# A change to a kernel

A Trainium2 kernel in raw Bass. Each change is traced through the code before it is run; then its result is given, and at the end why.

## The inputs

From the reference program:

~~~python
D_MODEL = 1024
BATCH = 1
SEQ = 1024
DEPTH = 2
GLA_HEADS = 4
GLA_DK = 64
GLA_DV = 128
GLA_GATE_RANK = 16
GLA_TAU = 16.0
GLA_CHUNK = 64
MLA_HEADS = 4
MLA_NOPE = 128
MLA_ROPE = 64
MLA_V = 128
MLA_Q_RANK = 256
MLA_KV_RANK = 128
ROPE_THETA = 10000.0
ATTN_BLOCK = 128
D_GLA = GLA_HEADS * GLA_DV
D_MLA = MLA_HEADS * MLA_V
D_MIX = D_GLA + D_MLA
D_FF = 4 * D_MODEL
N_MOD = 6
RMS_EPS = 1e-6
IN_SIZES = (GLA_HEADS * GLA_DK, GLA_HEADS * GLA_DK, D_GLA, D_GLA, GLA_GATE_RANK,
            MLA_Q_RANK, MLA_KV_RANK, MLA_ROPE)
D_IN = sum(IN_SIZES)
DEPTH_2 = 1
HEAD_DIM = 64
D_ATTN = D_MODEL // 2
N_HEADS = D_ATTN // HEAD_DIM
DILATED_GROUPS = ((128, 1), (512, 4), (2048, 16))
N_GROUPS = len(DILATED_GROUPS)
N_QKV = 3 * N_GROUPS * N_HEADS * HEAD_DIM
D_HYENA = D_MODEL // 2
HYENA_ORDER = 2
FILTER_EMB = 33
FILTER_WIDTH = 64
DECAY_TARGET = 1e-2
FAST_DECAY_PCT = 0.3
SLOW_DECAY_PCT = 1.5
N_IN = N_QKV + D_ATTN + 3 * D_HYENA + D_HYENA + 2 * D_MODEL
LN_EPS = 1e-5
def setup_inputs(seed=0):
    out = dict(first_inputs(seed))
    for name, value in second_inputs(seed + 1).items():
        if name != "x":
            out[name + "_2"] = value
    return out
def setup_inputs(seed=0):
    import zlib
    import numpy as np
    out = dict(_drawn_inputs(seed))
    spreads = {}
    factors = {'gla_out_norm': 7.305,
     'q_a_norm': 8.0,
     'kv_a_norm': 8.0,
     'q_norm_nope': 8.0,
     'k_norm_nope': 8.0,
     'q_norm_rope': 8.0,
     'k_norm_rope': 8.0,
     'b_ada_2': 54.908,
     'b_in_2': 64.0,
     'conv_b_2': 64.0,
     'filt_freq_2': 13.216,
     'filt_bias_2': 25.211,
     'w_proj_attn_2': 10.452,
     'b_out_2': 64.0,
     'ln_b_2': 5.907,
     'filt_b2_2': 2.941,
     'filt_b3_2': 4.241}
    for name, (base, spread) in spreads.items():
        noise = np.random.default_rng([zlib.crc32(name.encode()), seed]).standard_normal(out[name].shape)
        drawn = base * np.exp(spread * noise) if base else spread * noise
        out[name] = __import__('jax').numpy.asarray(drawn.astype(out[name].dtype))
    for name, factor in factors.items():
        out[name] = (out[name] * factor).astype(out[name].dtype)
    return out
~~~

## The kernel

This version passes the check below. Parts that the changes do not touch are left out, as marked.

~~~python
import math
from contextlib import ExitStack
from dataclasses import dataclass
import numpy as np
import concourse.bass as bass
from concourse import mybir
from concourse.alu_op_type import AluOpType as ALU
F = mybir.dt.float32
R = mybir.dt.float32r
I32 = mybir.dt.int32
U8 = mybir.dt.uint8
ACT = mybir.ActivationFunctionType
AX = mybir.AxisListType
P = 128
HP = 64
S = 1024
HS = 512
# ... lines 18 to 28 left out
HALF = (slice(0, HS), slice(HS, S))
# ... lines 30 to 33 left out
    at = 0
# ... lines 35 to 59 left out
NVEC = vec_layout()
class Signal:
    every = []
    def __init__(self, sem):
        self.sem, self.n, self.at = sem, 0, {}
        Signal.every.append(self)
    def next(self, *event, by=1):
        self.n += by
        self.at[event] = self.n
        return self.sem, by
# ... lines 70 to 83 left out
def in_order(*parts):
    live = [[next(p), i, p] for i, p in enumerate(parts)]
    while live:
        first = min(live, key=lambda x: x[:2])
        first[0] = next(first[2], None)
        if first[0] is None:
            live.remove(first)
TILE = 11.3
FILTERS = 23.0
# ... lines 93 to 101 left out
def first_tile(at, step=2.4):
    return lambda k: at + step * k
def second_tile(at, step=2.4):
# ... lines 105 to 209 left out
def weight_places():
# ... lines 211 to 213 left out
    place, before, last = [], [], [None, None]
    n = 0
    for j, (key, _) in enumerate(WEIGHTS):
        if key in spare:
            place.append(spare[key])
            before.append(None)
        else:
            place.append(n % 2)
            before.append(last[n % 2])
# ... lines 223 to 225 left out
PLACE, BEFORE = weight_places()
class Memory:
    def __init__(self, nc, top):
        def sb(ctx, name, shape, dt=F):
            return ctx.enter_context(nc.sbuf_tensor(name, shape, dt))
        self.PS = top.enter_context(nc.psum_tensor("PS", [P, 8, HS], F))
        self.X = sb(top, "X", [P, 8, S])
# ... lines 233 to 242 stand in the diff
        self.mod = sb(top, "mod", [P, 120])
        self.mod1 = sb(top, "mod1", [P, 16])
        self.rstat = sb(top, "rstat", [P, 24])
        self.col = sb(top, "col", [P, 3])
        with ExitStack() as c:
            self.hst = sb(c, "hst", [P, S], R)
            self.wph = sb(c, "wph", [P, 2, 2, HS], R)
            self.wpl = sb(c, "wpl", [P, 2, 2, HS], R)
            with ExitStack() as c2:
                self.feat = sb(c2, "feat", [33, S])
                self.h12 = sb(c2, "h12", [P, HS])
# ... lines 254 to 272 left out
        with ExitStack() as mix:
            with ExitStack() as c:
                self.QK = sb(c, "QK", [P, 4, S])
                self.VT = sb(c, "VT", [P, 8, HS])
            self.wol = [sb(mix, "wol0", [P, 4, S], R), sb(mix, "wol1", [P, 4, S], R)]
# ... lines 278 to 281 left out
            with ExitStack() as c:
                hi, lo = sb(c, "hi1", [P, 8, S], R), sb(c, "lo1", [P, 8, S], R)
                self.norm1 = (hi, lo, self.QK, flat[:, 0:S])
                self.rang, self.rk = flat[:, S:S + HS], flat[:, S + HS:2 * S]
                self.rr = self.VT[:, 4:8, :]
                self.vf = sb(c, "vf", [P, 2, S])
                self.qd = sb(c, "qd", [P, S])
                self.kdT = sb(c, "kdT", [P, 7, P])
# ... lines 290 to 295 stand in the diff
                self.wkv = self.VT[:, 6:8, :].rearrange("p a b -> p (a b)")
                self.qp = sb(c, "qp", [P, 2, S])
                self.kp = sb(c, "kp", [P, S])
                self.rope = sb(c, "rope", [P, 2, S])
                self.pb = sb(c, "pb", [P, S + HS])
# ... lines 301 to 305 left out
                self.woh = sb(c, "woh", [P, 4, S], R)
                self.qx = [qx0, sb(c, "qx1", [P, S])]
            with ExitStack() as c:
                sb(c, "gap2", [P, 42, P * 2])
                self.wxh = sb(c, "wxh", [P, 3, S], R)
                self.wxl = sb(c, "wxl", [P, 3, S], R)
# ... lines 312 to 363 left out
def build(nc, D, out):
    Signal.every.clear()
    top = ExitStack()
    with top:
# ... lines 368 to 370 left out
        PS, X, raw, WH, WL, QK, VT = m.PS, m.X, m.raw, m.WH, m.WL, m.QK, m.VT
        ident, ones, vecs, mod, mod1 = m.ident, m.ones, m.vecs, m.mod, m.mod1
# ... lines 373 to 383 left out
        CONST, VECS = signal("const_loaded"), signal("vecs_loaded")
# ... lines 385 to 406 left out
        ML_PE, ML_ACT, ML_DVE = signal("mla_pe"), signal("mla_act"), signal("mla_dve")
# ... lines 408 to 419 left out
        CB_IN = [signal("spectrum_loaded_0"), signal("spectrum_loaded_1")]
        R_IN = [signal("gates_loaded_0"), signal("gates_loaded_1")]
        MG_PE, MG_ACT, MG_DVE = signal("merge_pe"), signal("merge_act"), signal("merge_dve")
# ... lines 423 to 429 stand in the diff
        def spare_norm_pe(pe):
            yield FIRST_BLOCKS - 0.8
            spare_pe(pe, 4, 2)
        def source(key):
            if key[0] == "wout":
                _, l, part, two = key
                return D["wout"][l, 2 * two:2 * two + 2, :, HS * part:HS * part + HS].rearrange("m p k -> p m k")
# ... lines 437 to 445 left out
        def table_low(j):
            key = WEIGHTS[j][0]
            src = D["dft"][1, key[1] * 4 + key[2]] if key[0] == "dft" else D["idft"][1, key[1]]
# ... lines 449 to 451 left out
        PLACES = [(WH[:, i, :], WL[:, i, :]) for i in range(2)] + [(m.wxh[:, i, :], m.wxl[:, i, :]) for i in range(3)]
# ... lines 453 to 469 left out
        def weights_sp(sp):
            for j, (key, _) in enumerate(WEIGHTS):
# ... lines 472 to 476 left out
                sp.dma_start(halves(to) if key[0] == "wout" else to, source(key)).then_inc(*W_RAW[j % 2].next(j, by=16))
                if is_table(j):
                    to, src = table_low(j)
# ... lines 480 to 482 left out
                    sp.dma_start(to[:, :], src).then_inc(*W_RAW[j % 2].next(j, by=16))
        def weights_act(act):
            for j in range(len(WEIGHTS)):
# ... lines 486 to 488 left out
                act.activation(PLACES[PLACE[j]][0], raw[:, j % 2, :], ACT.Copy).then_inc(*W_HI.next(j))
                if is_table(j):
                    act.activation(PLACES[PLACE[j]][1], table_low(j)[0][:, :], ACT.Copy).then_inc(*W_TABLE.next(j))
        def weights_dve(dve):
            for j in range(len(WEIGHTS)):
# ... lines 494 to 497 left out
                high, low = PLACES[PLACE[j]]
                dve.tensor_tensor(low, raw[:, j % 2, :], high.bitcast(F), ALU.subtract).then_inc(*W_LO.next(j))
        def weight_tile(j, k=8):
            return tuple(w.rearrange("p (k m) -> p k m", k=k) for w in PLACES[PLACE[j]])
        def ada_pool(pool):
            for k, (w, j, at) in enumerate(ADA):
# ... lines 504 to 510 left out
                if k == 104:
                    pool.wait_ge(*ADA_DOT[103])
                    pool.dma_start(m.cond[:, :], D["c_2"].partition_broadcast(P)).then_inc(*COND2_IN.next(0, by=16))
# ... lines 514 to 517 left out
                src = D["w_ada"][w, j] if w < 2 else D["w_ada_2"][j] if w == 2 else D["down_rows" if w == 3 else "out_rows"][j]
                pool.dma_start(m.adab[:, k % 2, :], src).then_inc(*ADA_IN[k % 2].next(k, by=16))
# ... lines 520 to 554 left out
        def gate_row_dve(dve, x):
            gate, ready, place, _, _, _ = gate_row(x)
            for hf in range(2):
# ... lines 558 to 561 left out
                for n in range(4):
                    dve.tensor_scalar(place[:, n * P:(n + 1) * P], ident, gate[:, 4 * hf + n:4 * hf + n + 1], None, ALU.mult).then_inc(
                        *GR_DVE.next("diagonal", x, hf))
        def gate_row_pe(pe, x):
            _, _, place, banks, _, _ = gate_row(x)
            for hf in range(2):
                yield gate_row_at(x) + 1.6 + 3.5 * hf
                pe.wait_ge(*GR_DVE["diagonal", x, hf])
                pe.matmul(bank[banks[hf]], ones[:, :], place, start=True, stop=True).then_inc(*GR_PE.next("row", x, hf))
        def gate_row_act(act, x):
            _, _, _, banks, to, free = gate_row(x)
            for hf in range(2):
# ... lines 574 to 576 left out
                act.activation(to[:, HALF[hf]], bank[banks[hf]], ACT.Copy).then_inc(*GR_ACT.next("row", x, hf))
        def setup_sp(sp):
            yield 0.0
            sp.dma_start(m.feat[:, :], D["feat"]).then_inc(*FE_FIRST.next(0, by=16))
            sp.dma_start(m.fw1[:, :], D["fw1"]).then_inc(*FE_FIRST.next(0, by=16))
            sp.dma_start(vecs[:, :], D["vecs"]).then_inc(*VECS.next(0, by=16))
            sp.dma_start(m.cond[:, :], D["c"].partition_broadcast(P)).then_inc(*COND_IN.next(0, by=16))
# ... lines 584 to 591 stand in the diff
            for nt in range(8):
                sp.dma_start(m.dec[:, nt, :], D["decay"][nt]).then_inc(*DEC_IN.next(0, by=16))
            for i in range(8):
                sp.dma_start(X[:, i, :], D["xT"][i * P:(i + 1) * P, :]).then_inc(*X_IN.next(0, by=16))
        def setup_pool(pool):
            yield 0.0
            pool.memset(m.ft[:, 0, :], 1.0).then_inc(*FE_POOL.next("ones"))
# ... lines 599 to 604 left out
        def feature_angle(dve, event, x, k, r):
            dve.wait_ge(*FE_DVE.now())
            for n, c in enumerate((C1, C2)):
# ... lines 608 to 611 left out
        def setup_dve(dve):
# ... lines 613 to 630 left out
            dve.wait_ge(*CONST[0])
            feature_low(dve, 1)
        def feature_low(dve, hf):
            rows = slice(64, P)
            dve.wait_ge(*FE_ACT["high", hf])
            dve.tensor_tensor(m.hst[rows, HALF[hf]], m.h3[rows, HALF[hf]], m.hst[rows, HALF[hf]].bitcast(F),
                              ALU.subtract).then_inc(*FE_DVE.next("low", hf))
# ... lines 638 to 641 left out
        def setup_weights_dve(dve):
            for cs in range(2):
# ... lines 644 to 646 left out
                for o in range(2):
                    dve.tensor_tensor(m.wpm[:, cs, o, :], m.w4[:, o, 0, :], m.w4[:, o, 1, :],
                                      ALU.subtract if cs else ALU.add).then_inc(*WPM.next("sum", cs, o))
            for cs in range(2):
                yield (21.5, 38.9)[cs]
                for o in range(2):
                    dve.wait_ge(*FE_ACT["weights", cs, o])
                    dve.tensor_tensor(m.wpl[:, cs, o, :], m.wpm[:, cs, o, :], m.wph[:, cs, o, :].bitcast(F),
                                      ALU.subtract).then_inc(*WPM.next("low", cs, o))
# ... lines 656 to 667 left out
        def setup_act(act):
# ... lines 669 to 673 left out
            for i in range(2):
                yield 12.0 + 7 * i
                act.wait_ge(*FE_DVE["angle", i])
                act.activation(m.h12[:, :], m.fred[:, 1, 0:HS], ACT.Sin, bias=0.0).then_inc(*FE_ACT.next(i))
            for hf in range(2):
# ... lines 679 to 682 left out
                act.activation(m.hst[:, HALF[hf]], m.h3[:, HALF[hf]], ACT.Copy).then_inc(*FE_ACT.next("high", hf))
        def setup_weights_act(act):
            for cs in range(2):
                yield (14.0, 22.5)[cs]
                for o in range(2):
                    act.wait_ge(*WPM["sum", cs, o])
                    act.activation(m.wph[:, cs, o, :], m.wpm[:, cs, o, :], ACT.Copy).then_inc(*FE_ACT.next("weights", cs, o))
        def setup_pe(pe):
            yield 0.0
            early = m.ft[:, 0, :]
            rows = [slice(0, 64), slice(64, P)]
            pe.wait_ge(*FE_POOL["ones"])
            spare_pe(pe, 7, 1, early)
            pe.wait_ge(*FE_FIRST[0])
            for hf in range(2):
                mm = pe.matmul(PS[rows[hf], 0, :], m.fw1[:, :], m.feat[:, HALF[hf]], start=True, stop=True)
            mm.then_inc(*FE_PE.next(0))
            spare_pe(pe, 7, 4, early)
            yield 13.0
            pe.wait_ge(*FE_IN[0])
            pe.wait_ge(*FE_ACT[0])
            for hf in range(2):
                mm = pe.matmul(PS[rows[hf], 1, :], m.fw2[rows[hf], :], m.h12[rows[hf], :], start=True, stop=True)
            mm.then_inc(*FE_PE.next(1))
            spare_pe(pe, 7, 4, early)
            yield 20.5
            pe.wait_ge(*FE_ACT[1])
            for hf in range(2):
                pe.matmul(bank[2 + hf], m.fw3[rows[hf], :], m.h12[rows[hf], :], start=True, stop=True).then_inc(
                    *FE_PE.next(2, hf))
            spare_pe(pe, 7, 4, early)
# ... lines 714 to 716 left out
        def filters_pe(pe):
            for cs, nt, at in FILTER_TICKS:
                yield FILTERS + 12 + at
                par, n4 = nt // 4, nt % 4
                if cs == 0 and nt == 0:
                    pe.wait_ge(*CONST[0])
                    pe.wait_ge(*W4_IN[0])
                    pe.wait_ge(*FE_ACT[2, 0])
                    for o in range(2):
                        pe.matmul(PS[0:1, o, :], m.h3[R64, 0:1], m.w4[R64, o, 0, :], start=True,
                                  stop=True).then_inc(*FI_PE.next("middle", o))
                if cs == 0 and nt in (0, 2):
                    pe.wait_ge(*FE_DVE["low", nt // 2])
                for o in range(2):
                    if nt == 0:
                        pe.wait_ge(*WPM["low", cs, o])
                    if nt > 1 or cs:
                        pe.wait_ge(*FI_DVE["value", (cs, nt - 2, o) if nt > 1 else (0, 6 + nt, o)])
                    tokens = slice(par + 256 * n4, par + 256 * n4 + 255, 2)
                    pe.matmul(filter_bank(nt, o), m.hst[:, tokens], m.wph[:, cs, o, :], start=True, stop=False)
                    pe.matmul(filter_bank(nt, o), m.hst[:, tokens], m.wpl[:, cs, o, :], start=False, stop=True).then_inc(
                        *FI_PE.next(cs, nt, o))
        def filters_dve(dve):
            for cs, nt, at in FILTER_TICKS:
# ... lines 741 to 743 left out
                for o in range(2):
                    s = (2 * nt + o) % 4
                    dve.wait_ge(*FI_PE[cs, nt, o])
                    if 16 * cs + 2 * nt + o > 3:
                        was = (cs, nt - 2, o) if nt > 1 else (0, nt + 6, o)
                        dve.wait_ge(*FI_ACT["high", was])
# ... lines 750 to 782 left out
        def filter_spectra_pe(pe):
            for cs in range(2):
                for mt in range(4):
                    j = TILE_OF["dft", cs, mt][0]
                    wh, wl = weight_tile(j)
                    for nt in range(8):
                        yield filter_tick(cs, mt, nt)
                        par = nt // 4
                        if mt == 0:
                            pe.wait_ge(*FI_DVE["low", (cs, nt, 0)])
                            pe.wait_ge(*FI_POOL["low", (cs, nt, 1)])
                        if nt == 0:
                            pe.wait_ge(*W_TABLE[j])
                        if nt % 4 == 0 and (cs or mt):
                            was = (cs, mt - 1) if mt else (0, 3)
                            pe.wait_ge(*(FI_DVE["sum", was, 1] if par else FI_ACT["even", was, 1]))
                        for w, r in ((wh, m.hh), (wh, m.hl), (wl, m.hh)):
                            for o in range(2):
                                mm = pe.matmul(bank[2 * o + par], w[:, nt, :], r[:, nt, o, :],
                                               start=nt % 4 == 0 and w is wh and r is m.hh,
                                               stop=nt % 4 == 3 and w is wl)
                        if cs == 0 and mt == 3 or nt in (3, 7):
                            mm.then_inc(*W_MM.next(j, nt))
                            W_MM.at[j,] = W_MM.n
# ... lines 807 to 873 left out
        FIRST_SUMS = FILTERS + 93.5
        FIRST_ROOTS = FILTERS + 94.5
        FIRST_BLOCKS = filter_tick(1, 3, 7) + 4.8
        def first_norm_pe(pe):
# ... lines 878 to 882 left out
        def first_norm_act(act):
# ... lines 884 to 954 left out
        def half_norm_pe(pe, l, part):
# ... lines 956 to 1004 left out
        def half_norm_act(act, l, part):
# ... lines 1006 to 1040 left out
        def gemm_by_halves_pe(pe, j, at, hi, lo, b, free, step=1.4):
# ... lines 1042 to 1053 left out
        def gemm_pe(pe, j, at, hi, lo, b, first, free, step=1.4):
# ... lines 1055 to 1091 left out
        def win_first_pe(pe, l):
# ... lines 1093 to 1101 left out
        def win_pe(pe, l):
# ... lines 1103 to 1119 left out
        def win_act(act, l):
# ... lines 1121 to 1186 left out
        def rope_act(act):
            for hf in range(2):
                for x in range(2):
                    yield rope_at(hf) + 6 + 0.5 * x
                    act.wait_ge(*RO_DVE["angle", hf, 1])
                    act.activation(m.rr[:, 2 * hf + x, :], m.rr[:, 2 * hf + x, :], ACT.Sin, bias=0.0).then_inc(
                        *RO_ACT.next(hf, x))
# ... lines 1194 to 1196 left out
        def mixer_table(act, l):
# ... lines 1198 to 1376 left out
        def gla_levels_pe(pe, l):
            for pr in range(2):
                q, k = QK[:, 2 * pr, :], QK[:, 2 * pr + 1, :]
                before = None
                for lv in [7] + list(range(7)):
                    lhs, rhs = (k, q) if lv == 7 else (LEVEL[:, lv % 2, :],) * 2
                    for g4 in range(2):
# ... lines 1384 to 1393 left out
                        for x in range(4):
                            c = slice((4 * g4 + x) * P, (4 * g4 + x + 1) * P)
                            for hd in range(2):
                                rows = slice(64 * hd, 64 * hd + 64)
# ... lines 1398 to 1422 left out
        def gla_outputs_pe(pe, l):
            for pr in range(2):
# ... lines 1425 to 1445 left out
                for u in range(4):
# ... lines 1447 to 1449 left out
                    pe.matmul(bank[2 if u % 2 else 7], ones[:, :], X[:, u % 2, HALF[0]], start=True, stop=True).then_inc(
                        *GL_PE.next("norm", l, 4 * pr + u))
        def gla_exponents_dve(dve, l):
            for pr in range(2):
                for u in range(4):
                    hd, hf = divmod(u, 2)
                    a1, a2 = X[:, u % 2, HALF[0]], X[:, u % 2, HALF[1]]
                    yield unit_norm_at(l, pr) + ((5.8, 6.5, 14.8, 17.4) if pr else (5.8, 8.4, 14.8, 19.2))[u]
                    dve.wait_ge(*GL_ACT["spread", l, 4 * pr + u])
                    dve.scalar_tensor_tensor(out=a1, in0=m.vf[:, hd, HALF[hf]], scalar=0.0, in1=a1, op0=ALU.min,
                                             op1=ALU.subtract).then_inc(*DVE_OWN.next())
                    dve.wait_ge(*DVE_OWN.now())
                    dve.scalar_tensor_tensor(out=a2, in0=a2, scalar=-0.5, in1=a1, op0=ALU.mult, op1=ALU.add).then_inc(
# ... lines 1463 to 1479 left out
        def gla_outputs_act(act, l):
            for pr in range(2):
                for hd in range(2):
                    for g4 in range(2):
                        yield out_at(l, pr) + 4.4 * (2 * hd + g4) + 3.7
                        act.wait_ge(*GL_PE["out", l, pr, hd, g4])
                        act.activation(QK[:, 2 * pr + hd, HALF[g4]], bank[2 if g4 else 7], ACT.Copy).then_inc(
                            *GL_ACT.next("out", l, pr, hd, g4))
        def gla_squares_act(act, l):
            for pr in range(2):
                for u in range(4):
                    hd, hf = divmod(u, 2)
                    a1 = X[:, u % 2, HALF[0]]
# ... lines 1493 to 1498 left out
                    act.activation(a1, QK[:, 2 * pr + hd, HALF[hf]], ACT.Square, bias=0.0).then_inc(
                        *GL_ACT.next("square", l, 4 * pr + u))
        def gla_spread_act(act, l):
            for pr in range(2):
                for u in range(4):
                    hd, hf = divmod(u, 2)
                    a1, a2 = X[:, u % 2, HALF[0]], X[:, u % 2, HALF[1]]
# ... lines 1506 to 1508 left out
                    act.activation(a1, m.vf[:, hd, HALF[hf]], ACT.Abs, bias=0.0).then_inc(*ACT_OWN.next())
                    act.wait_ge(*ACT_OWN.now())
                    act.activation(a1, a1, ACT.Exp, bias=0.0, scale=-1.0).then_inc(*ACT_OWN.next())
# ... lines 1512 to 1515 left out
                    act.activation(a1, a1, ACT.Ln, bias=1.0).then_inc(*GL_ACT.next("spread", l, 4 * pr + u))
# ... lines 1517 to 1544 left out
        def mla_units(l):
# ... lines 1546 to 1581 left out
            for hf in range(2):
                tq.append(put(2 * hf, "norm", hf, src=mq, dst=mq, gain=[vc(f"q_a{l}", i) for i in range(2)], mat=ones, n=256,
                              rows=P, after=None))
# ... lines 1585 to 1605 left out
        def unit_done(l, u):
            sig = ML_ACT if u.kind in ("project", "values") else ML_DVE
            return sig["done", l, u.lane, u.i]
        def bank_left(l, u):
            if u.kind == "newton":
                return ML_DVE["read", l, u.lane, u.i]
            return ML_ACT["rstd", l, u.lane, u.i] if u.kind == "norm" else unit_done(l, u)
        def scratch_left(l, units, i):
            had = [u for u in units[:i] if u.kind in ("norm", "newton", "rotate")]
            return had[-1] if had else None
# ... lines 1616 to 1621 stand in the diff
            sp.dma_start(m.wkv[:, :], D["w_kv_up"][l]).then_inc(*ML_WKV.next(l, by=16))
            yield mixer_at(l) - 0.5
            sp.wait_ge(*W_MM[TILE_OF["win", l, 3][0]])
            sp.dma_start(m.wq[:, :, :], D["w_q_up"][l]).then_inc(*ML_W.next(l, by=16))
            if l == 0:
                sp.wait_ge(*RO_OUT[1])
            for x in range(2):
                sp.dma_start(m.rope[:, x, :], D["sp_rope"][x]).then_inc(*ML_ROPE.next(l, by=16))
        def mla_pe(pe, l, lane):
            units = mla_units(l)[0][lane]
            b = 3 + lane
            for u in units:
                yield u.at + (1 if u.kind in ("norm", "newton") else 0)
                if u.kind in ("copy", "exchange"):
                    continue
                if u.i:
                    pe.wait_ge(*bank_left(l, units[u.i - 1 - (units[u.i - 1].kind in ("copy", "exchange"))]))
# ... lines 1639 to 1644 stand in the diff
                                       stop=x == len(u.src) - 1)
                elif u.kind == "project":
                    pe.wait_ge(*unit_done(l, u.after))
                    pe.wait_ge(*(ML_WKV if len(u.w) == 1 else ML_W)[l])
                    for x, (w, r) in enumerate(zip(u.w, u.rhs)):
                        mm = pe.matmul(bank[b], w, r[:, HALF[u.hf]], start=x == 0, stop=x == len(u.w) - 1)
                elif u.kind == "rotate":
                    pe.wait_ge(*unit_done(l, u.after))
                    mm = pe.matmul(PS[0:u.rows, b, :], m.rotm[0:u.rows, 0:u.rows], u.src[0:u.rows, HALF[u.hf]],
                                   start=True, stop=True)
                else:
                    pe.wait_ge(*unit_done(l, u.after))
                    for x in range(4):
                        ch = 4 * u.hf + x
                        mm = pe.matmul(PS[:, b, x * P:(x + 1) * P], m.mkv[:, ch * P:(ch + 1) * P],
                                       m.wkv[:, HS + u.head * P:HS + (u.head + 1) * P], start=True, stop=True)
                mm.then_inc(*ML_PE.next(l, lane, u.i))
# ... lines 1662 to 1664 left out
        def mla_act(act, l, lane):
# ... lines 1666 to 1668 left out
            for u in units:
                yield u.at + (0 if u.kind in ("norm", "newton") else 0.6 if u.kind == "values" and (u.head, u.hf) == (1, 0) else 1.8)
                if u.kind in ("norm", "newton"):
                    if u.after is not None:
                        act.wait_ge(*unit_done(l, u.after))
                    elif u.rows == 64:
# ... lines 1675 to 1681 left out
                    was = scratch_left(l, units, u.i)
                    if was:
                        act.wait_ge(*unit_done(l, was))
                    elif lane == 3:
# ... lines 1686 to 1691 stand in the diff
                    act.wait_ge(*ML_PE[l, lane, u.i])
                    act.activation(a1, PS[0:u.rows, b, :], ACT.Ln, bias=m.col[0:u.rows, 0:1], scale=1.0 / u.n).then_inc(
                        *ACT_OWN.next())
                    act.wait_ge(*ACT_OWN.now())
                    act.activation(a1, a1, ACT.Exp, bias=0.0, scale=-0.5).then_inc(*ML_ACT.next("rstd", l, lane, u.i))
                    if u.kind == "newton":
                        act.wait_ge(*ML_ACT.now())
                        act.activation(a2, a1, ACT.Square, bias=0.0).then_inc(*ML_ACT.next("again", l, lane, u.i))
                elif u.kind == "project":
                    act.wait_ge(*ML_PE[l, lane, u.i])
                    head_left(act, l, u.head)
                    act.activation(u.dst[:, HALF[u.hf]], bank[b], ACT.Copy).then_inc(*ML_ACT.next("done", l, lane, u.i))
                elif u.kind == "values":
                    act.wait_ge(*ML_PE[l, lane, u.i])
                    head_left(act, l, u.head)
                    act.activation(m.vt[:, u.head % 2, 4 * u.hf:4 * u.hf + 4, :], by_block(bank[b], 4), ACT.Copy).then_inc(
                        *ML_ACT.next("done", l, lane, u.i))
        def mla_dve(dve, l, lane):
            units = mla_units(l)[0][lane]
            b = 3 + lane
            s1, s2 = SCRATCH[lane]
# ... lines 1713 to 1718 stand in the diff
                        dve.scalar_tensor_tensor(out=a2, in0=PS[0:u.rows, b, :], scalar=EPS * u.n, in1=a2, op0=ALU.add,
                                                 op1=ALU.mult).then_inc(*ML_DVE.next("read", l, lane, u.i))
                        dve.wait_ge(*ML_DVE.now())
                        dve.tensor_scalar(a2, a2, -0.5 / u.n, 1.5, ALU.mult, ALU.add).then_inc(*DVE_OWN.next())
                        dve.wait_ge(*DVE_OWN.now())
                        dve.tensor_tensor(a1, a1, a2, ALU.mult).then_inc(*DVE_OWN.next())
                        dve.wait_ge(*DVE_OWN.now())
                    else:
                        dve.wait_ge(*ML_ACT["rstd", l, lane, u.i])
                    for d, x, g in zip(u.dst, u.src, u.gain):
                        step = dve.scalar_tensor_tensor(out=d[0:u.rows, HALF[u.hf]], in0=x[0:u.rows, HALF[u.hf]], scalar=g,
                                                        in1=a1, op0=ALU.mult, op1=ALU.mult)
                    step.then_inc(*ML_DVE.next("done", l, lane, u.i))
                elif u.kind == "rotate":
                    yield u.at + 1
                    x, to = u.src[0:u.rows, HALF[u.hf]], u.dst[0:u.rows, HALF[u.hf]]
                    dve.wait_ge(*ML_PE[l, lane, u.i])
                    dve.wait_ge(*ML_ROPE[l])
                    dve.tensor_tensor(a2, PS[0:u.rows, b, :], m.rope[0:u.rows, 0, HALF[u.hf]], ALU.mult)
                    dve.tensor_tensor(to, x, m.rope[0:u.rows, 1, HALF[u.hf]], ALU.mult).then_inc(*DVE_OWN.next())
                    dve.wait_ge(*DVE_OWN.now())
                    dve.tensor_tensor(to, to, a2, ALU.add).then_inc(*ML_DVE.next("done", l, lane, u.i))
                elif u.kind == "exchange":
# ... lines 1742 to 1744 left out
                    dve.tensor_copy(u.dst[0:64, HALF[u.hf]], u.src[64:128, HALF[u.hf]]).then_inc(
# ... lines 1746 to 1820 left out
        def attend_dve(dve, l, h, qb):
# ... lines 1822 to 1826 left out
            dve.tensor_tensor(s[:, qb * P:w], s[:, qb * P:w], m.negm[:, :], ALU.add).then_inc(*DVE_OWN.next())
# ... lines 1828 to 1838 left out
            if large:
# ... lines 1840 to 1843 left out
                dve.tensor_copy(m.pT[:, 4:qb + 1, :], by_block(PS[:, 1, 0:(qb - 3) * P], qb - 3)).then_inc(
                    *AT_DVE.next("turned", l, h, qb))
        def attend_act(act, l, h, qb):
# ... lines 1847 to 1860 left out
            act.activation(m.pT[:, x0:x0 + n, :], by_block(PS[:, 0 if large else 2, 0:n * P], n), ACT.Copy).then_inc(
# ... lines 1862 to 1864 left out
            act.activation(OM[:, h, qb * P:(qb + 1) * P], PS[:, 7 if large else 1, 0:P], ACT.Copy).then_inc(
# ... lines 1866 to 1869 left out
        def wout_sp(sp, l):
# ... lines 1871 to 1873 left out
            for i in (4, 5, 6, 7):
                sp.dma_start(X[:, i, :], D["sp_x"][i]).then_inc(*XB_IN.next(l, by=16))
            yield unit_norm_at(l, 1)
            sp.wait_ge(*GL_PE["out", l, 1, 1, 1])
            for i in (2, 3):
                sp.dma_start(X[:, i, :], D["sp_x"][i]).then_inc(*XB_IN.next(l, by=16))
            yield unit_norm_at(l, 1) + 21
            sp.wait_ge(*GL_DVE["normed", l, 7])
            for i in (0, 1):
                sp.dma_start(X[:, i, :], D["sp_x"][i]).then_inc(*XB_IN.next(l, by=16))
# ... lines 1884 to 1966 left out
        def wout_sums_dve(dve, l):
            for part in range(2):
                for x in range(16):
# ... lines 1970 to 1977 left out
                    rows = X[:, n, HALF[hf]]
# ... lines 1979 to 2154 left out
        QB = [m.qb0[:, :], X2[:, 0, :]]
# ... lines 2156 to 2158 left out
        MB = [X[:, 3 + g, :] for g in range(3)]
        LB, DN = X[:, 6, :], X[:, 7, :]
# ... lines 2161 to 2177 left out
        def project_act(act):
            for p, tile in enumerate(PROJECTED):
# ... lines 2180 to 2183 left out
                for hf in range(2):
                    yield project_end(p, hf) + 0.1 + 0.2 * hf
                    act.wait_ge(*half_done(TILE_OF["win2", tile][0], hf))
                    if tile < 56:
# ... lines 2188 to 2193 left out
                        dst = (QB[u % 2], m.kb[u % 2][:, 64:64 + S], m.vb[:, 64:64 + S])[n]
# ... lines 2195 to 2293 left out
        def dilated_spread_pe(pe):
            for u in range(12):
                for q in range(-1, 3 if u % 3 == 2 else 0):
# ... lines 2297 to 2303 left out
                    src = LB if q >= 0 else MB[u % 3]
# ... lines 2305 to 2447 left out
        def dilated_spread_act(act):
            for u in range(12):
                g = u % 3
                for q in range(-1, 3 if g == 2 else 0):
# ... lines 2452 to 2459 left out
                    dst = LB if q >= 0 else MB[g]
# ... lines 2461 to 2496 left out
        def rest_dve(dve):
            for n in range(20):
# ... lines 2499 to 2506 left out
                if 4 <= n < 16:
                    j = n - 4
                    pad = m.pad[:, n % 2, :]
                    dst = X[:, j, :] if j < 8 else X2[:, j - 8, :]
# ... lines 2511 to 2521 left out
                dst = Yb[:, n, :] if n < 4 else X2[:, n - 16, :]
# ... lines 2523 to 2844 left out
        def wout2_sp(sp):
            for i in range(8):
# ... lines 2847 to 2851 left out
                sp.dma_start(X[:, i, :], D["sp_x"][i]).then_inc(*XB2_IN[i // 4].next(0, by=16))
# ... lines 2853 to 2887 left out
        def wout2_dve(dve):
# ... lines 2889 to 2894 left out
            for n in range(8):
# ... lines 2896 to 2899 left out
                dve.tensor_tensor(X[:, n, :], X[:, n, :], MEAN, ALU.subtract).then_inc(*FO_DVE.next("shifted", n))
# ... lines 2901 to 2921 left out
        def last_norm_pe(pe):
            for hf in range(2):
# ... lines 2924 to 2927 left out
                pe.matmul(bank[hf], ones[:, :], MERGED_SUM[:, HALF[hf]], start=True, stop=True).then_inc(
# ... lines 2929 to 2935 left out
        def last_norm_act(act):
            for hf in range(2):
                yield wout2_at(1) + 1.0 + 0.1 * hf
                act.wait_ge(*LS_PE["mean", hf])
                act.activation(MEAN[:, HALF[hf]], bank[hf], ACT.Copy, scale=1.0 / S).then_inc(*LS_ACT.next("mean", hf))
            for n in range(7):
# ... lines 2942 to 2948 left out
                act.activation(SQUARE if n else SQUARES, X[:, n, :], ACT.Square, bias=0.0).then_inc(*LS_ACT.next("square", n))
            yield ends_at(0) - 4
            act.preload_act_table_set(EXPLN)
            for hf in range(2):
# ... lines 2953 to 2955 left out
                act.activation(LAST[:, HALF[hf]], X[:, 7, HALF[hf]], ACT.Square, bias=0.0).then_inc(*LS_ACT.next("square", 7, hf))
# ... lines 2957 to 2962 left out
                act.activation(m.ftmp[:, 0, HALF[hf]], y, ACT.Square, bias=0.0).then_inc(*LS_ACT.next("again", hf))
        def last_norm_dve(dve):
            for n in range(1, 7):
                yield wout2_end(n, 1) + 3.2
                dve.wait_ge(*LS_ACT["square", n])
# ... lines 2968 to 2982 left out
        def final_dve(dve):
            for hf in range(2):
                for i in range(8):
# ... lines 2986 to 2988 left out
                    dve.wait_ge(*LS_ACT[("square", i, hf) if i == 7 else ("square", i)])
# ... lines 2990 to 2997 left out
        def final_sp(sp):
            for hf in range(2):
                for i in range(8):
                    yield final_at(hf, i) + 1.8
                    sp.wait_ge(*FN_ACT[i, hf])
                    sp.dma_start(out[i * P:(i + 1) * P, HALF[hf]], X[:, i, HALF[hf]]).then_inc(*OUT.next(0, by=16))
            sp.wait_ge(*OUT[0])
        def per_layer(part, engine):
            return [part(engine, l) for l in range(DEPTH)]
        def sp_program(sp):
            in_order(weights_sp(sp), setup_sp(sp), filter_spectra_sp(sp), rope_sp(sp), *per_layer(win_sp, sp),
                     *per_layer(gla_sp, sp), *per_layer(mla_sp, sp), *per_layer(wout_sp, sp),
                     second_sp(sp), project_sp(sp), merge_sp(sp), wout2_sp(sp), final_sp(sp))
        def blocks(part, engine):
            return [part(engine, l, h, qb) for l in range(DEPTH) for h in range(4) for qb in range(8)]
        def lanes(part, engine):
            return [part(engine, l, lane) for l in range(DEPTH) for lane in range(4)]
# ... lines 3015 to 3021 stand in the diff
                     project_first_pe(pe), project_pe(pe), dilated_values_pe(pe), dilated_pe(pe), dilated_spread_pe(pe), rest_pe(pe), turned_pe(pe), spectrum_pe(pe), inverse_pe(pe),
                     merge_pe(pe), wout2_pe(pe), last_norm_pe(pe))
        def dve_program(dve):
            in_order(weights_dve(dve), ada_dve(dve), setup_dve(dve), setup_weights_dve(dve), setup_cond_dve(dve), filters_dve(dve), filter_spectra_dve(dve),
                     first_squares_dve(dve), *norms(first_norm_dve, half_norm_dve, dve), *per_layer(win_dve, dve), rope_dve(dve),
                     *per_layer(gla_decays_dve, dve), *per_layer(gla_levels_dve, dve), *per_layer(gla_states_dve, dve), *per_layer(gla_exponents_dve, dve),
                     *per_layer(gla_normed_dve, dve), *lanes(mla_dve, dve),
                     *blocks(attend_dve, dve), *per_layer(wout_dve, dve), *per_layer(wout_sums_dve, dve), *per_layer(mlp_dve, dve), *per_layer(last_group_dve, dve), shift_dve(dve), *[gate_row_dve(dve, x) for x in range(2)],
                     dilated_dve(dve), dilated_sums_dve(dve), rest_dve(dve), turned_dve(dve), spectrum_dve(dve), product_dve(dve),
# ... lines 3031 to 3037 stand in the diff
                     project_act(act), dilated_values_act(act), dilated_act(act), dilated_spread_act(act), rest_act(act), turned_act(act),
                     spectrum_act(act), inverse_act(act), merge_act(act), merged_act(act), wout2_act(act), last_norm_act(act), final_act(act))
        def pool_program(pool):
            in_order(ada_pool(pool), setup_pool(pool), filters_pool(pool), *per_layer(gla_pool, pool), product_pool(pool))
# ... lines 3042 to 3054 left out
def two_parts(table):
    part, power = np.frexp(table)
    high = np.ldexp(np.round(part * 2048) / 2048, power)
# ... lines 3058 to 3154 left out
        win.append(tiles(np.concatenate([m, kv, q, gq, gk, gv, go], axis=1)))
# ... lines 3156 to 3175 left out
def kernel(**inputs):
# ... lines 3177 to 3180 left out
    arrays, D = {}, {}
    for name, a in arrange(x).items():
        a = np.ascontiguousarray(a)
        arrays[f"in_{name}"] = a
        D[name] = nc.dram_tensor(f"in_{name}", a.shape, mybir.dt.from_np(a.dtype), kind="ExternalInput").ap()
    for name, shape in SCRATCH.items():
        D[name] = nc.dram_tensor(name, shape, F, kind="Internal").ap()
# ... lines 3188 to 3191 left out
~~~

## The check

Each version is built for the chip and then run in the instruction-level simulator with its race detector on. The run must end, and the outputs must be finite and agree with the reference within bounds. A version can fail by a data race, a semaphore race, a deadlock, NaN or inf, wrong values, a read of memory that it has not written, or a refusal by the build. The simulator fills memory that was never written with NaN and refuses most reads of bytes that still belong to an earlier tile.

## Change 1, to the kernel above

~~~diff
--- before.py
+++ after.py
@@ -233,10 +233,14 @@
         self.raw = sb(top, "raw", [P, 2, S])
         self.WH = sb(top, "WH", [P, 2, S], R)
         self.WL = sb(top, "WL", [P, 2, S], R)
+        with ExitStack() as c:
+            self.adab_r = sb(c, "adab_r", [P, 2, S], R)
+            sb(c, "gap3", [P, NVEC])
+            self.const_r = sb(c, "const_r", [P, 4, P], R)
         self.adab = sb(top, "adab", [P, 2, S])
         self.vecs = sb(top, "vecs", [P, NVEC])
         self.const = sb(top, "const", [P, 4, P])
-        self.ident, self.ones, self.onesbd, self.rotm = (self.const[:, i, :] for i in range(4))
+        self.ident, self.ones, self.onesbd, self.rotm = (self.const_r[:, i, :].bitcast(F) for i in range(4))
         self.negm = sb(top, "negm", [P, P])
         self.lmask = sb(top, "lmask", [P, 8, P], U8)
         self.cond = sb(top, "cond", [P, S])
@@ -290,6 +294,11 @@
                 self.st = sb(c, "st", [P, 7, P])
                 self.wg = sb(c, "wg", [P, 256])
                 self.el = sb(c, "el", [P, 8])
+            with ExitStack() as c:
+                sb(c, "gap5", [P, 9, S])
+                sb(c, "gap6", [P, HS])
+                self.pb_r = sb(c, "pb_r", [P, S + HS], R)
+                self.pT_r = sb(c, "pT_r", [P, 12, P], R)
             with ExitStack() as c:
                 self.wq = sb(c, "wq", [P, 2, 768])
                 qx0 = sb(c, "qx0", [P, S])
@@ -423,7 +432,7 @@
         XB_IN, XB2_IN = signal("x_back"), [signal("x_back_2_0"), signal("x_back_2_1")]
         FO_ACT, FO_DVE = signal("wout2_act"), signal("wout2_dve")
         FN_ACT, FN_DVE, OUT = signal("final_act"), signal("final_dve"), signal("out_stored")
-        SPARE = m.const[:, :, :].rearrange("p a b -> p (a b)")
+        SPARE = m.const_r[:, :, :].bitcast(F).rearrange("p a b -> p (a b)")
         def spare_pe(pe, b, n, x=SPARE):
             for _ in range(n):
                 pe.matmul(bank[b], x[:, 0:P], x, start=True, stop=True)
@@ -584,8 +593,8 @@
             sp.dma_start(m.fw2[:, :], D["fw2"]).then_inc(*FE_IN.next(0, by=16))
             sp.dma_start(m.fw3[:, :], D["fw3"]).then_inc(*FE_IN.next(0, by=16))
             sp.dma_start(m.w4[:, :, :, :].rearrange("p a b c -> p (a b c)"), D["fw4"]).then_inc(*W4_IN.next(0, by=16))
-            for dst, name in ((ident, "ident"), (ones, "ones"), (m.onesbd, "onesbd"), (m.rotm, "rotm"), (m.negm, "negm")):
-                sp.dma_start(dst[:, :], D[name]).then_inc(*CONST.next(0, by=16))
+            for i, name in enumerate(("ident", "ones", "onesbd", "rotm", "negm")):
+                sp.dma_start(m.const[:, i, :] if i < 4 else m.negm[:, :], D[name]).then_inc(*CONST.next(0, by=16))
             sp.dma_start(m.fso[0:1, 0, :, :], D["fbias"]).then_inc(*FBIAS_IN.next(0, by=16))
             yield 2.0
             sp.dma_start(m.lmask[:, :, :], D["lmask"]).then_inc(*LM_IN.next(0, by=16))
@@ -1616,6 +1625,15 @@
         SCRATCH = [(m.t1[:, HALF[0]], m.t2[:, HALF[0]]), (m.t1[:, HALF[1]], m.t2[:, HALF[1]]),
                    (m.pb[:, 0:HS], m.pb[:, HS:S])]
         SCRATCH.append(tuple(m.pT[:, 4 * x:4 * x + 4, :].rearrange("p a b -> p (a b)") for x in range(2)))
+        SPLIT = [(m.adab_r[:, 0, HALF[x]], m.adab_r[:, 1, HALF[x]]) for x in range(2)] + [(m.pb_r[:, 0:HS], m.pb_r[:, HS:S])]
+        SPLIT.append(tuple(m.pT_r[:, 4 * x:4 * x + 4, :].rearrange("p a b -> p (a b)") for x in range(2)))
+        def ones_act(act):
+            yield 50.0
+            act.wait_ge(*CONST[0])
+            act.activation(m.const_r[:, :, :], m.const[:, :, :], ACT.Copy).then_inc(*ML_ACT.next("ones"))
+        def ones_pe(pe):
+            yield FIRST_SUMS - 0.1
+            pe.wait_ge(*ML_ACT["ones"])
         def mla_sp(sp, l):
             yield out_at(l, 1) + 18
             sp.wait_ge(*GL_PE["out", l, 1, 1, 1])
@@ -1639,6 +1657,13 @@
                 else:
                     pe.wait_ge(*GL_DVE["picked", l, 1, 6, 1])
                 if u.kind in ("norm", "newton"):
+                    if len(u.src) == 1:
+                        pe.wait_ge(*ML_DVE["rest", l, lane, u.i])
+                        mat = m.const_r[0:u.rows, 2 if u.mat is m.onesbd else 1, 0:u.rows]
+                        for x, a in enumerate(SPLIT[lane]):
+                            mm = pe.matmul(PS[0:u.rows, b, :], mat, a[0:u.rows, :], start=x == 0, stop=x == 1)
+                        mm.then_inc(*ML_PE.next(l, lane, u.i))
+                        continue
                     pe.wait_ge(*ML_ACT["square", l, lane, u.i])
                     for x, a in enumerate(SCRATCH[lane][:len(u.src)]):
                         mm = pe.matmul(PS[0:u.rows, b, :], u.mat[0:u.rows, 0:u.rows], a[0:u.rows, :], start=x == 0,
@@ -1686,6 +1711,8 @@
                         act.wait_ge(*W_MM[TILE_OF["win", l, 3][0]])
                     for x, a in zip(u.src, (s1, s2)):
                         sq = act.activation(a[0:u.rows, :], x[0:u.rows, HALF[u.hf]], ACT.Square, bias=0.0)
+                    if len(u.src) == 1:
+                        sq = act.activation(SPLIT[lane][1][0:u.rows, :], u.src[0][0:u.rows, HALF[u.hf]], ACT.Square, bias=0.0)
                     sq.then_inc(*ML_ACT.next("square", l, lane, u.i))
                     yield u.at + 2
                     a1, a2 = s1[0:u.rows, :], s2[0:u.rows, :]
@@ -1713,6 +1740,12 @@
             for u in units:
                 a1, a2 = s1[0:u.rows, :], s2[0:u.rows, :]
                 if u.kind in ("norm", "newton"):
+                    if len(u.src) == 1:
+                        yield u.at + 0.9
+                        dve.wait_ge(*ML_ACT["square", l, lane, u.i])
+                        high, low = SPLIT[lane][1][0:u.rows, :], SPLIT[lane][0][0:u.rows, :]
+                        dve.tensor_tensor(low, a1, high.bitcast(F), ALU.subtract).then_inc(
+                            *ML_DVE.next("rest", l, lane, u.i))
                     yield u.at + (4 if u.kind == "norm" else 5.4 if u.late else 4.5)
                     if u.kind == "newton":
                         dve.wait_ge(*ML_ACT["again", l, lane, u.i])
@@ -3015,7 +3048,7 @@
         def norms(first, by_halves, engine):
             return [first(engine)] + [by_halves(engine, l, x) for l, x in ((0, 1), (1, 0), (1, 1), (2, 0))]
         def pe_program(pe):
-            in_order(setup_pe(pe), filters_pe(pe), filter_spectra_pe(pe), *norms(first_norm_pe, half_norm_pe, pe), spare_norm_pe(pe), *per_layer(win_first_pe, pe), *per_layer(win_pe, pe),
+            in_order(setup_pe(pe), filters_pe(pe), filter_spectra_pe(pe), ones_pe(pe), *norms(first_norm_pe, half_norm_pe, pe), spare_norm_pe(pe), *per_layer(win_first_pe, pe), *per_layer(win_pe, pe),
                      *per_layer(win_values_pe, pe), *per_layer(gla_decays_pe, pe), *per_layer(gla_levels_pe, pe),
                      *per_layer(gla_outputs_pe, pe), *lanes(mla_pe, pe),
                      *blocks(attend_pe, pe), *per_layer(wout_pe, pe), *per_layer(mlp_first_pe, pe), *per_layer(mlp_pe, pe), *per_layer(last_group_pe, pe), shift_pe(pe), *[gate_row_pe(pe, x) for x in range(2)],
@@ -3031,7 +3064,7 @@
                      spread_inverse_dve(dve), inverse_dve(dve), merge_dve(dve), merged_dve(dve), wout2_dve(dve), merged_sum_dve(dve), last_norm_dve(dve), final_dve(dve))
         def act_program(act):
             in_order(weights_act(act), setup_act(act), setup_weights_act(act), filters_act(act), filter_spectra_act(act), first_squares_act(act),
-                     *norms(first_norm_act, half_norm_act, act), *per_layer(win_act, act), rope_act(act), *per_layer(mixer_table, act),
+                     ones_act(act), *norms(first_norm_act, half_norm_act, act), *per_layer(win_act, act), rope_act(act), *per_layer(mixer_table, act),
                      *per_layer(gla_decays_act, act), *per_layer(gla_outputs_act, act), *per_layer(gla_squares_act, act),
                      *per_layer(gla_spread_act, act), *per_layer(gla_gates_act, act), *lanes(mla_act, act),
                      *blocks(attend_act, act), *per_layer(wout_act, act), *per_layer(mlp_act, act), *per_layer(last_group_act, act), shift_act(act), *[gate_row_act(act, x) for x in range(2)],
~~~

### Trace

1. The hunks in order.
- Memory, top: a closed scope allocates `adab_r` [P,2,S] R, `gap3` [P,NVEC] and `const_r` [P,4,P] R just before `adab`, `vecs`, `const`. `ident`, `ones`, `onesbd`, `rotm` become fp32 views of `const_r`.
- Memory, mixer: a closed scope with `gap5` [P,9,S], `gap6` [P,HS], `pb_r` [P,S+HS] R, `pT_r` [P,12,P] R.
- `SPARE` becomes a view of `const_r`.
- `setup_sp`: four constants go by DMA to `m.const[:, i, :]`, `negm` as before; five increments of `CONST`.
- New `SPLIT` per lane; new `ones_act` (copy `const` to `const_r`, `ML_ACT "ones"`) and `ones_pe` (a wait).
- `mla_pe`: single-source norm units run two float32r matmuls over `SPLIT[lane]`, after `ML_DVE "rest"`.
- `mla_act`: a second `Square` into `SPLIT[lane][1]`.
- `mla_dve`: a subtract into `SPLIT[lane][0]`, incrementing `"rest"`.
- `pe_program` and `act_program` gain `ones_pe` and `ones_act`.

2. Addresses of the top aliases. The scope closes before `adab` is allocated, and the sizes match one for one: `adab_r` 8192 B against `adab` 8192 B, `gap3` against `vecs`, `const_r` 2048 B against `const` 2048 B. So `const_r` lies on the bytes of `const`, and `adab_r` on `adab`. No space is added at this level.

3. Addresses of the mixer aliases. The offset of `pb_r` is 9·4096 + 2048 = 38912 B. In the scope that holds `pb`: `wq` 2·768·4 = 6144, `qx0` 4096, `qp` 8192, `kp` 4096, `rope` 8192, sum 30720. The diff hunk ends after `qx0`, and the lines between it and `wkv` are partly unseen; 38912 − 30720 = 8192 is two [P,S] tiles, which fits `t1` and `t2` only if they are allocated there. Those lines are not printed. The new scope totals 38912 + 6144 + 6144 = 51200 B, below the neighbouring scope, which holds 30720 + 6144 (`pb`) + 16384 (`woh`) + 4096 (`qx1`) = 57344 B from printed lines alone. Space closes.

4. Lanes 0 and 1: `SPLIT` points at `adab_r`, `SCRATCH` at `m.t1`, `m.t2`. Are `t1`, `t2` views of `adab`? Their definition is left out. If they are separate tiles in the mixer scope (step 3's 8192 B), then `SPLIT[0]`, `SPLIT[1]` write the bytes of `adab`, which `ada_pool` fills: `pool.dma_start(m.adab[:, k % 2, :], src)`, with timing left out. Nothing in the new code waits on `ADA_IN` or `ADA_DOT`. If the 8192 B are instead `vt` or another tile and `t1`, `t2` are `adab` halves, the old waits cover it. The shape of `SPLIT`, `adab_r[:, 0, HALF[x]]` and `adab_r[:, 1, HALF[x]]`, mirrors `t1[:, HALF[x]]`, `t2[:, HALF[x]]` exactly, as lanes 2 and 3 mirror `pb` and `pT`. This stays open on unseen lines and carries no verdict.

5. Who writes `const_r` before its first read? Only `ones_act`: `yield 50.0`, `act.wait_ge(*CONST[0])`, then the copy. `CONST.at[0]` is overwritten five times and ends at 80, so the wait covers all five DMAs. The copy reads `const` and writes the same bytes element by element in place. Its one consumer wait is `ones_pe` at `FIRST_SUMS - 0.1` = 23 + 93.5 − 0.1 = 116.4 on PE only.

6. PE readers of the constants. `setup_pe` passes `early` to every `spare_pe`, so `SPARE` is not read there. `filters_pe` reads `h3`, `w4`, `hst`, `wph`, `wpl`; none is a constant. It holds `pe.wait_ge(*CONST[0])` at its first tick, yet the printed matmuls use no constant; that wait served later PE readers by queue order. `filter_spectra_pe` reads weights and `hh`, `hl`. `first_norm_pe` starts near `FIRST_SUMS` = 116.5, behind `ones_pe`. `spare_norm_pe` sits at `FIRST_BLOCKS - 0.8`, after the last filter tick; that tick's value is left out. For the printed lines the PE wait at 116.4 closes it.

7. Readers on other engines. `setup_dve` has, near its end, `dve.wait_ge(*CONST[0])`, a wait for the DMA only. `gate_row_dve` reads `ident` late, after many DVE waits on PE and ACT results that follow the copy; for example `dve.wait_ge(*ML_PE[l, lane, u.i])` follows PE's wait on `"ones"`. That chain orders it. A DVE or Pool reader of `ident` or `ones` earlier than such a chain is not printed; the filter code at lines 750 to 782 is left out.

8. `ML_ACT` numbering. `"ones"` takes value 1, since `in_order` emits tick 50 before any `mla_act` tick. Later events shift by one through `Signal.at`. All increments come from ACT instructions, which the Trainium skill's PSUM page calls a strict FIFO queue. `ones_pe` reads `ML_ACT["ones"]`; `mla_pe` already read ACT events the same way, and the lookup code is left out.

9. The two `Square` instructions in `mla_act`. For one source the loop writes `s1` only; the new line writes `SPLIT[lane][1]`, the bytes of `s2`. Different bytes, so no write against write. The increment moves to the second instruction, and FIFO order makes it cover the first. The earlier users of `s2` are covered by `act.wait_ge(*unit_done(l, was))`, which includes rotate units, whose last instruction reads `a2`.

10. The subtract. `dve.tensor_tensor(low, a1, high.bitcast(F), ALU.subtract)` after `ML_ACT "square"`: `low` lies on `a1`, an in-place elementwise form. Both SBUF inputs start at partition 0, so the quadrant rule holds. The pattern is fp32 inputs with a float32r output, all in SBUF.

11. The matmuls. Both operands are R: `const_r[0:rows, 1 or 2, 0:rows]` and `SPLIT[lane]`; first trip `start=True` on low, second `stop=True` on high, N = 512, one bank `3 + lane`. The sum is mat·(low + high), the full square. `u.mat is m.onesbd` compares the same object if `mla_units` passes `m.onesbd`; the call is left out. `ML_PE.next` fires once, and `continue` skips the common increment.

12. After the matmul. ACT waits `ML_PE`, then writes `a1` with `Ln` and `a2` with `Square`, on bytes PE has finished reading. These writes use the names `s1`, `s2`; the next unit rewrites `s1` under `s1`, high under the R name, and `low` under the R name before PE reads them. Each read follows a write under its own name: DVE reads `a1` after ACT wrote `s1`. For rotate, `a2` is written before it is read. `pT` and `pb` are rewritten in attention before use.

13. Deadlock. Emission ticks per unit: ACT at `u.at`, DVE at `u.at + 0.9`, PE at `u.at + 1`, ACT at `+2`, DVE at `+4`, `+4.5` or `+5.4`. The new DVE wait depends on ACT's square, which waits on `unit_done` of earlier units. If `u.after` is finished by DVE at its own `at + 4` (or 4.5 or 5.4), and the dependent unit's `u.at + 0.9` comes before that tick, DVE would block on a square that needs a later DVE instruction. Lanes interleave likewise. The unit times are left out; ACT's blocking at `u.at` already presumes producers sit earlier.

14. Weighing. No printed line gives a certain fault. The open risks are the identity of `t1`/`t2` with `adab`, an early unprinted reader of the constants, and DVE tick order. The riskiest new access is the in-place copy into `const_r`, closed by `pe.wait_ge(*ML_ACT["ones"])`. A pass is forecast.

Verdict before the run: it passes the check (chance of passing: 62 in 100).

### Result

The version passed the check.

## Why change 1 passed

A near version read memory that it had not written, or went out of bounds:

~~~text
RuntimeError: Attempt to read data for sbuf tensor const (id: 15) accessed memory that's potentially conflicting with
  - const_r (line 230, 
~~~

From that version to this one:

~~~diff
--- before.py
+++ after.py
@@ -241,6 +241,5 @@
         self.vecs = sb(top, "vecs", [P, NVEC])
         self.const = sb(top, "const", [P, 4, P])
-        self.ident, self.rotm = self.const[:, 0, :], self.const[:, 3, :]
-        self.ones, self.onesbd = (self.const_r[:, i, :].bitcast(F) for i in (1, 2))
+        self.ident, self.ones, self.onesbd, self.rotm = (self.const_r[:, i, :].bitcast(F) for i in range(4))
         self.negm = sb(top, "negm", [P, P])
         self.lmask = sb(top, "lmask", [P, 8, P], U8)
@@ -434,5 +433,5 @@
         FO_ACT, FO_DVE = signal("wout2_act"), signal("wout2_dve")
         FN_ACT, FN_DVE, OUT = signal("final_act"), signal("final_dve"), signal("out_stored")
-        SPARE = m.const[:, :, :].rearrange("p a b -> p (a b)")
+        SPARE = m.const_r[:, :, :].bitcast(F).rearrange("p a b -> p (a b)")
         def spare_pe(pe, b, n, x=SPARE):
             for _ in range(n):
@@ -595,6 +594,6 @@
             sp.dma_start(m.fw3[:, :], D["fw3"]).then_inc(*FE_IN.next(0, by=16))
             sp.dma_start(m.w4[:, :, :, :].rearrange("p a b c -> p (a b c)"), D["fw4"]).then_inc(*W4_IN.next(0, by=16))
-            for dst, name in ((ident, "ident"), (m.const[:, 1, :], "ones"), (m.const[:, 2, :], "onesbd"), (m.rotm, "rotm"), (m.negm, "negm")):
-                sp.dma_start(dst[:, :], D[name]).then_inc(*CONST.next(0, by=16))
+            for i, name in enumerate(("ident", "ones", "onesbd", "rotm", "negm")):
+                sp.dma_start(m.const[:, i, :] if i < 4 else m.negm[:, :], D[name]).then_inc(*CONST.next(0, by=16))
             sp.dma_start(m.fso[0:1, 0, :, :], D["fbias"]).then_inc(*FBIAS_IN.next(0, by=16))
             yield 2.0
@@ -1632,5 +1631,5 @@
             yield 50.0
             act.wait_ge(*CONST[0])
-            act.activation(m.const_r[:, 1:3, :], m.const[:, 1:3, :], ACT.Copy).then_inc(*ML_ACT.next("ones"))
+            act.activation(m.const_r[:, :, :], m.const[:, :, :], ACT.Copy).then_inc(*ML_ACT.next("ones"))
         def ones_pe(pe):
             yield FIRST_SUMS - 0.1
~~~

`const_r` lies on the bytes of `const` (2048 B per partition), so one region has two names. The deciding rule is the checker's, shown in the message: a read under `const` is refused once `const_r` has claimed those bytes.

The near version copied only `m.const_r[:, 1:3, :]` (1024 B) and left `ident`, `rotm` and `SPARE` on `const`. `SPARE` spans all four slices, and `spare_norm_pe` reads it through `spare_pe(pe, 4, 2)`, including the two slices that `const_r` now owned. That is likely the refused read. The printed part of the message names no instruction, and `ident` or `rotm` are possible if the check goes by whole tensor. In the original kernel the same `SPARE` line was safe because `const` had no alias.

This version hands the region over once. The DMAs write `m.const[:, i, :]`. After `act.wait_ge(*CONST[0])` (80), `act.activation(m.const_r[:, :, :], m.const[:, :, :], ACT.Copy)` is the last printed read of `const` and writes all four slices. Every later reader that is printed uses a `const_r` view, and PE is held by `pe.wait_ge(*ML_ACT["ones"])` at tick 116.4.

The near fault looks like a naming matter, since the bytes still held the constants. Neither version was run on a chip.

The trace in hindsight. Steps 5 and 6 decided it, but never stated that no read under `const` follows the copy, which the near run tested.

Step 3 is false in "the lines between it and `wkv` are partly unseen": `wkv` directly follows `qx0`. The printed tiles put `pb` at 30720 B and `pb_r` at 38912 B, 8192 B apart, so the overlap assumed in steps 9, 10 and 12 does not hold for lanes 2 and 3.

Steps 4, 7, 11 and 13 rested on left-out lines; step 9 took FIFO order as completion order. The pass settles, in the simulator, the `adab` race, early constant readers, DVE tick order and any conflict on `pb_r` and `pT_r`.

To carry over. When a change lays a float32r alias over an existing SBUF tensor and writes through it, list every view of the old name, whole-tensor views such as `SPARE` included. Check that each later read uses the name that last wrote those bytes, and add up the gap sizes to confirm where the alias lands.
